# A change to a kernel

A Trainium2 kernel in Tile. Each change is traced through the code before it is run; then its result is given, and at the end why.

## The inputs

From the reference program:

~~~python
D_MODEL = 1024
BATCH = 1
SEQ = 1024
DEPTH = 1
CHUNK = 64
N_META = 16
Q_BLOCK = 128
EPS = 1e-6
NEG_INF = -1e30
ROPE_BASE = 10000.0
FOX_HEADS = 8
FOX_HEAD_DIM = D_MODEL // (2 * FOX_HEADS)
FOX_WIDTH = FOX_HEADS * FOX_HEAD_DIM
MLA_HEADS = 8
MLA_NOPE_DIM = 64
MLA_ROPE_DIM = 32
MLA_V_DIM = D_MODEL // (2 * MLA_HEADS)
MLA_Q_RANK = D_MODEL // 4
MLA_KV_RANK = D_MODEL // 8
MLA_QK_DIM = MLA_NOPE_DIM + MLA_ROPE_DIM
MLA_WIDTH = MLA_HEADS * MLA_V_DIM
D_MIX = FOX_WIDTH + MLA_WIDTH
IN_SPLITS = (FOX_WIDTH, FOX_WIDTH, FOX_WIDTH, FOX_HEADS, FOX_WIDTH,
             MLA_Q_RANK, MLA_KV_RANK, MLA_ROPE_DIM, MLA_WIDTH)
D_IN = sum(IN_SPLITS)
kernel_name = "hybrid_fox_mla_parallel_heads"
_drawn_inputs = setup_inputs
def setup_inputs(seed: int = 0) -> dict:
    key = jax.random.key(seed)
    ks = jax.random.split(key, 14)
    n = jax.random.normal
    f32 = jnp.float32
    return {
        "x": n(ks[0], (BATCH, SEQ, D_MODEL), f32),
        "meta": n(ks[1], (N_META, D_MODEL), f32),
        "norm_pre": 1.0 + 0.05 * n(ks[2], (DEPTH, D_MODEL), f32),
        "norm_post": 1.0 + 0.05 * n(ks[3], (DEPTH, D_MODEL), f32),
        "w_in": n(ks[4], (DEPTH, D_MODEL, D_IN), f32) * D_MODEL ** -0.5,
        "b_f": 2.0 + 0.5 * n(ks[5], (DEPTH, FOX_HEADS), f32),
        "q_norm": 1.0 + 0.05 * n(ks[6], (DEPTH, MLA_Q_RANK), f32),
        "w_uq": n(ks[7], (DEPTH, MLA_Q_RANK, MLA_HEADS * MLA_QK_DIM), f32) * MLA_Q_RANK ** -0.5,
        "kv_norm": 1.0 + 0.05 * n(ks[8], (DEPTH, MLA_KV_RANK), f32),
        "w_ukv": n(ks[9], (DEPTH, MLA_KV_RANK, MLA_HEADS * (MLA_NOPE_DIM + MLA_V_DIM)), f32) * MLA_KV_RANK ** -0.5,
        "w_out": n(ks[10], (DEPTH, D_MIX, D_MODEL), f32) * D_MIX ** -0.5,
    }
def setup_inputs(seed=0):
    import zlib
    import numpy as np
    out = dict(_drawn_inputs(seed))
    spreads = {}
    factors = {'q_norm': 5.054, 'kv_norm': 3.14}
    for name, (base, spread) in spreads.items():
        noise = np.random.default_rng([zlib.crc32(name.encode()), seed]).standard_normal(out[name].shape)
        drawn = base * np.exp(spread * noise) if base else spread * noise
        out[name] = __import__('jax').numpy.asarray(drawn.astype(out[name].dtype))
    for name, factor in factors.items():
        out[name] = (out[name] * factor).astype(out[name].dtype)
    return out
~~~

## The kernel

This version passes the check below.

~~~python
from collections import deque
from contextlib import ExitStack
from itertools import zip_longest
import concourse.bass as bass
import concourse.tile as tile
from concourse import mybir
from concourse._compat import with_exitstack
from concourse.masks import make_identity
F32 = mybir.dt.float32
F32R = mybir.dt.float32r
BF16 = mybir.dt.bfloat16
F16 = mybir.dt.float16
I32 = mybir.dt.int32
AF = mybir.ActivationFunctionType
ALU = mybir.AluOpType
AX = mybir.AxisListType
PSUM = bass.MemoryType.PSUM
DRAM = bass.MemoryType.DRAM
P = 128
D = 1024
S = 1024
NM = 16
L = NM + S
NC = D // P
NT = S // P
H = 8
HD = 64
EPS = 1e-6
MASKED = -(2.0**100)
PSCALE = 32768.0
CHUNKS = ((0, 346), (346, 346), (692, 348))
XA = NM + S // 2
XCHUNKS = ((0, 264), (264, 264), (XA, 512))
HALVES = ((0, 512), (512, 512))
COL_FQ, COL_FK, COL_FV, COL_F, COL_FG = 0, 512, 1024, 1536, 1544
COL_CQ, COL_CKV, COL_KR, COL_MG = 2056, 2312, 2440, 2472
@with_exitstack
def hybrid_kernel(ctx, tc, x, meta, norm_pre, norm_post, w_in, b_f, q_norm, w_uq, kv_norm, w_ukv, w_out,
                  rope_nat, rope_q, out):
    nc = tc.nc
    V, A, G, T, SY = nc.vector, nc.scalar, nc.gpsimd, nc.tensor, nc.sync
    def pool(name, bufs=1, space=None, side=None):
        kw = {}
        if space is not None:
            kw["space"] = space
        if side is not None:
            kw["side"] = side
        st = ExitStack()
        return st.enter_context(tc.tile_pool(name=name, bufs=bufs, **kw)), st
    dram, dram_st = pool("dram", space=DRAM)
    ctx.enter_context(dram_st)
    lat_d = dram.tile([2, 4, P, L], F32, name="lat_d")
    vm_d = dram.tile([NT + 1, P, H, 2, HD], F16, name="vm_d")
    og_d = dram.tile([8, P, S], F32, name="og_d")
    mg_d = dram.tile([4, P, S], F32, name="mg_d")
    cum_d = dram.tile([2, H, L], F32, name="cum_d")
    y_d = dram.tile([6, P, D], F32, name="y_d")
    const, const_st = pool("const")
    ctx.enter_context(const_st)
    ident = const.tile([P, P], F32, name="ident")
    make_identity(nc, ident)
    ident16 = const.tile([P, P], BF16, name="ident16")
    V.tensor_copy(ident16, ident)
    tri = const.tile([P, P], BF16, name="tri")
    G.memset(tri, 0.0)
    G.affine_select(tri, tri, pattern=[[-1, P]], compare_op=ALU.is_ge, fill=MASKED, base=0, channel_multiplier=1)
    blk = const.tile([P, 64], BF16, name="blk")
    G.memset(blk, 0.0)
    G.memset(blk[0:64, :], MASKED)
    zo = const.tile([P, 2], F32, name="zo")
    G.memset(zo, 0.0)
    G.memset(zo[64:65, 1:2], 1.0)
    G.memset(zo[96:97, 1:2], 1.0)
    def fill(eng, t, p0, p1, n, k):
        (A.copy if eng is A else eng.tensor_copy)(t[p0:p1, 0:n], zo[p0:p1, k : k + 1].to_broadcast([p1 - p0, n]))
    eps_t = const.tile([P, 1], F32, name="eps_t")
    V.memset(eps_t, EPS)
    tiny = const.tile([P, 1], F32, name="tiny")
    G.memset(tiny, 1e-30)
    ones16 = const.tile([P, P], BF16, name="ones16")
    G.memset(ones16, 1.0)
    inv_f = const.tile([P, 4], F32, name="inv_f")
    inv_m = const.tile([P, 4], F32, name="inv_m")
    gcol = const.tile([P, NC], F32, name="gcol")
    gq = const.tile([P, 2], F32, name="gq")
    gkv = const.tile([P, 1], F32, name="gkv")
    bf = const.tile([P, H], F32, name="bf")
    warm = const.tile([P, 1], F32, name="warm")
    A.activation(warm, eps_t, AF.Sqrt)
    V_pool, V_st = pool("vp", side="left")
    ctx.enter_context(V_st)
    Vt = V_pool.tile([P, NT + 1, H + 1, 2, HD], F16, name="Vt")
    xb_pool, xb_st = pool("xb", side="right")
    ctx.enter_context(xb_st)
    xBh = xb_pool.tile([P, NC, S // 2], F32R, name="xBh")
    xBl = xb_pool.tile([P, NC, S // 2], F32R, name="xBl")
    fw, fw_st = pool("fw", bufs=2, side="right")
    ctx.enter_context(fw_st)
    xa_pool, xat_st = pool("xat", side="right")
    xAh = xa_pool.tile([P, NC, XA], F32R, name="xAh")
    xAl = xa_pool.tile([P, NC, XA], F32R, name="xAl")
    def xT(lo, c, c0, n):
        t, o = (((xAh, xAl), 0), ((xBh, xBl), XA))[c0 >= XA]
        return t[lo][:, c, c0 - o : c0 - o + n]
    def split(raw, hi, lo, hi_eng, lo_eng):
        if hi_eng is A:
            A.copy(hi, raw)
        else:
            hi_eng.tensor_copy(hi, raw)
        lo_eng.tensor_tensor(lo, raw, hi.bitcast(F32), ALU.subtract)
    def rsqrt_mean(pl, ss, n, tag):
        sd = pl.tile([P, n], F32, name="sd", tag=f"sd{tag}", bufs=2)
        A.activation(sd, ss, AF.Sqrt, bias=eps_t)
        r0 = pl.tile([P, n], F32, name="r0", tag=f"r0{tag}", bufs=2)
        V.reciprocal(r0, sd)
        v = pl.tile([P, n], F32, name="v", tag=f"v{tag}", bufs=2)
        V.tensor_scalar(v, ss, EPS, -0.5, ALU.add, ALU.mult)
        V.tensor_tensor(v, v, r0, ALU.mult)
        V.tensor_tensor(v, v, r0, ALU.mult)
        r = pl.tile([P, n], F32, name="r", tag=f"r{tag}", bufs=2)
        V.scalar_tensor_tensor(r, v, 1.5, r0, ALU.add, ALU.mult)
        return r
    a2, a2_st = pool("a2", side="left")
    a1, a1_st = pool("a1", side="left")
    xa, xa_st = pool("xa", side="right")
    xs, xs_st = pool("xs", bufs=2, side="right")
    ps_a, ps_a_st = pool("ps_a", bufs=4, space=PSUM)
    ps_t, ps_t_st = pool("ps_t", bufs=4, space=PSUM)
    xTmh = xa.tile([P, NC, P], F32R, name="xTmh")
    xTml = xa.tile([P, NC, P], F32R, name="xTml")
    rnat = xa.tile([P, NT + 1, 64], F32, name="rnat")
    fnat = xa.tile([P, NT + 1, H], F32, name="fnat")
    W1 = 424
    w1h = a1.tile([P, NC, W1], F32R, name="w1h")
    w1l = a1.tile([P, NC, W1], F32R, name="w1l")
    w2h = a2.tile([P, NC, 512], F32R, name="w2h")
    w2l = a2.tile([P, NC, 512], F32R, name="w2l")
    wv = w_in[0].rearrange("(c p) n -> p c n", p=P)
    gB = xa.tile([P, D], F32, name="gB")
    wkv = w_ukv[0].rearrange("p (h k d) -> p k h d", k=2, d=HD)
    wv_h = xa.tile([P, H, HD], F32R, name="wv_h")
    wv_l = xa.tile([P, H, HD], F32R, name="wv_l")
    scale_f = xa.tile([P, 512], BF16, name="scale_f")
    scale_m = xa.tile([P, 512], BF16, name="scale_m")
    def load_ukv(k, hi, lo, pl, tag):
        raw = pl.tile([P, 2, H, HD], F32, name="wkr", tag=tag, bufs=2)[:, 0]
        SY.dma_start(raw, wkv[:, k], allow_slow_non_contiguous=True)
        V.tensor_scalar(raw, raw, gkv, None, ALU.mult)
        split(raw, hi, lo, A, V)
        return raw
    xts = {}
    def load_x(t):
        if t < 4:
            xt = xs.tile([P, D], F32, name=f"xt{t}", tag="xt")
        else:
            xt = fw.tile([P, D], F32, name=f"xt{t}", tag="wr", bufs=2)
        if t == 0:
            G.memset(xt[0:96, :], 0.0)
            SY.dma_start(xt[96:112, :], meta)
            SY.dma_start(xt[112:128, :], meta)
        else:
            SY.dma_start(xt, x[0, (t - 1) * P : t * P, :])
        xts[t] = xt
    raws = deque()
    def load_w(k, cols):
        pl, tag = ((fw, "wr"), (xa, "wr2"))[k % 2]
        raw = pl.tile([P, 2, 512], F32, name="wraw", tag=tag, bufs=2)
        o = 0
        for c0, n in cols:
            SY.dma_start(raw[:, :, o : o + n], wv[:, 2 * (k % 4) : 2 * (k % 4) + 2, c0 : c0 + n],
                         allow_slow_non_contiguous=True)
            o += n
        raws.append(raw)
    def load_w1(k):
        load_w(k, ((COL_CQ, 416), (COL_F, 8)))
    def load_w2(k):
        load_w(k, ((COL_FV, 512),))
    def split_w1(k):
        raw = raws.popleft()
        split(raw[:, :, 0:W1], w1h[:, 2 * k : 2 * k + 2, :], w1l[:, 2 * k : 2 * k + 2, :], A, V)
    def split_w2(k):
        raw = raws.popleft()
        split(raw, w2h[:, 2 * k : 2 * k + 2, :], w2l[:, 2 * k : 2 * k + 2, :], V, G)
        for c in range(2 * k, 2 * k + 2):
            sq = xa.tile([P, 512], BF16, name="sq", tag="sq", bufs=2)
            A.activation(sq, raw[:, c - 2 * k, :], AF.Square, scale=gcol[:, c : c + 1])
            T.matmul(wsum, ones16, sq, start=c == 0, stop=c == NC - 1)
    def xh(t, c):
        return xTmh[:, c, :] if t == 0 else xT(0, c, NM + (t - 1) * P, P)
    def xl(t, c):
        return xTml[:, c, :] if t == 0 else xT(1, c, NM + (t - 1) * P, P)
    def natural_groups(pss, wh, wl, lo, n, c0=0, c1=NC):
        for c in range(c0, c1):
            for t, ps in pss:
                o = ps[:, lo : lo + n]
                T.matmul(o, xh(t, c), wh[:, c, lo : lo + n], start=c == 0, stop=False)
                T.matmul(o, xh(t, c), wl[:, c, lo : lo + n], start=False, stop=False)
                T.matmul(o, xl(t, c), wh[:, c, lo : lo + n], start=False, stop=c == NC - 1)
    def norm(t):
        xt = xts[t]
        junk = xa.tile([P, D], BF16, name="junk", tag="vs", bufs=2)
        ss = xs.tile([P, 1], F32, name="ss", tag="ssx", bufs=2)
        A.activation(junk, xt, AF.Square, scale=D**-0.5, accum_out=ss)
        r = rsqrt_mean(xs, ss, 1, "x")
        V.scalar_tensor_tensor(xt, xt, r, gB, ALU.mult, ALU.mult)
    def turn(t):
        xt = xts.pop(t)
        for g in range(2):
            pt = ps_t.tile([P, 4, P], F32, name="pt", tag="pt")
            for k in range(4):
                c = 4 * g + k
                T.transpose(pt[:, k, :], xt[:, c * P : (c + 1) * P], ident)
            sl = slice(4 * g, 4 * g + 4)
            if t == 0:
                split(pt, xTmh[:, sl, :], xTml[:, sl, :], A, V)
                split(pt[:, :, 112:128], xAh[:, sl, 0:NM], xAl[:, sl, 0:NM], A, V)
            else:
                split(pt, xT(0, sl, NM + (t - 1) * P, P), xT(1, sl, NM + (t - 1) * P, P), A, V)
    def split_v(src, scale, hi, lo):
        vs = xa.tile([P, H, HD], F32, name="vs", tag="vs", bufs=2)
        V.tensor_tensor(vs, src.rearrange("p (h d) -> p h d", d=HD), scale.rearrange("p (h d) -> p h d", d=HD), ALU.mult)
        A.copy(hi, vs)
        G.tensor_tensor(lo, vs, hi, ALU.subtract)
    def column_scales(ss, n, scale):
        b = xa.tile([P, 512], F32, name="bound", tag="vs", bufs=2)
        A.activation(b, ss, AF.Sqrt, scale=float(n), bias=tiny)
        bits = b.bitcast(I32)
        V.tensor_scalar(bits, bits, 0x7F800000, None, ALU.bitwise_and)
        V.tensor_scalar(bits, bits, -1.0, float(268 << 23), ALU.mult, ALU.add)
        V.tensor_copy(scale, b)
    def inverse_scales(scale, inv):
        pt = ps_t.tile([P, 4], F32, name="pinv", tag="pt")
        for k in range(4):
            T.matmul(pt[:, k : k + 1], scale[:, k * P : (k + 1) * P], ident16[:, 0:1], start=True, stop=True)
        V.tensor_scalar(inv.bitcast(I32), pt.bitcast(I32), -1.0, float(254 << 23), ALU.mult, ALU.add)
    def psa(name):
        return ps_a.tile([P, 512], F32, name=name, tag="psa")
    def latents(t):
        ps = psa("ps1")
        lo = 256 if t == 0 else 0
        natural_groups([(t, ps)], w1h, w1l, lo, W1 - lo)
        latents_out(t, ps)
    def latents_out(t, ps):
        nt = xs.tile([P, 448], F32, name="nt", tag="nt", bufs=1)
        junk = xa.tile([P, D], BF16, name="junk2", tag="vs", bufs=2)
        ss = xs.tile([P, 2], F32, name="ss2", tag="ss2", bufs=2)
        if t > 0:
            A.activation(junk[:, 0:256], ps[:, 0:256], AF.Square, scale=1.0 / 16.0, accum_out=ss[:, 0:1])
        else:
            V.memset(ss[:, 0:1], 1.0)
        A.activation(junk[:, 0:128], ps[:, 256:384], AF.Square, scale=P**-0.5, accum_out=ss[:, 1:2])
        r = rsqrt_mean(xs, ss, 2, "l")
        if t > 0:
            V.tensor_scalar(nt[:, 0:256], ps[:, 0:256], r[:, 0:1], 96.0**-0.5, ALU.mult, ALU.mult)
        V.tensor_scalar(nt[:, 256:384], ps[:, 256:384], r[:, 1:2], None, ALU.mult)
        kr = xs.tile([P, 40], F32, name="kr", tag="kr", bufs=2)
        V.tensor_copy(kr, ps[:, 384:424])
        t1 = xs.tile([P, 32], F32, name="t1", tag="t1", bufs=2)
        G.tensor_tensor(t1, kr[:, 0:32], rnat[:, t, 0:32], ALU.mult)
        t2 = xs.tile([P, 32], F32, name="t2", tag="t2", bufs=2)
        G.tensor_tensor(t2[:, 0:16], kr[:, 16:32], rnat[:, t, 32:48], ALU.mult)
        G.tensor_tensor(t2[:, 16:32], kr[:, 0:16], rnat[:, t, 48:64], ALU.mult)
        G.tensor_tensor(nt[:, 384:416], t1, t2, ALU.add)
        G.tensor_tensor(nt[:, 416:448], t1, t2, ALU.add)
        G.tensor_copy(fnat[:, t, :], kr[:, 32:40])
        nts[t] = nt
    nts, lts = {}, {}
    def latents_T(t):
        nt = nts.pop(t)
        b0 = 2 if t == 0 else 0
        pt = ps_t.tile([P, 4, P], F32, name="pl", tag="pt")
        for b, c0 in ((0, 0), (1, 128), (2, 256), (3, 320)):
            if b >= b0:
                T.transpose(pt[:, b, :], nt[:, c0 : c0 + P], ident)
        lat = xs.tile([P, 2, 4, P], F32R, name="lat", tag="lat", bufs=1)
        split(pt[:, b0:, :], lat[:, 0, b0:, :], lat[:, 1, b0:, :], A, V)
        if t == 0:
            for k in range(2):
                SY.dma_start(lat_d[k, 2:4, :, 0:NM].rearrange("b p k -> p b k"), lat[:, k, 2:4, 112:128].bitcast(F32))
        else:
            SY.dma_start(lat_d[:, :, :, NM + (t - 1) * P : NM + t * P].rearrange("h b p k -> p h b k"), lat.bitcast(F32))
        lts[t] = lat[:, 0, 2, :], lat[:, 1, 2, :]
    def latents_V(t):
        lh, ll = lts.pop(t)
        pv = ps_a.tile([P, 512], F32, name="pv", tag="psa")
        T.matmul(pv, lh, wv_h.rearrange("p h d -> p (h d)"), start=True, stop=False)
        T.matmul(pv, lh, wv_l.rearrange("p h d -> p (h d)"), start=False, stop=False)
        T.matmul(pv, ll, wv_h.rearrange("p h d -> p (h d)"), start=False, stop=True)
        vm = xs.tile([P, H, 2, HD], F16, name="vm", tag="vm", bufs=1)
        split_v(pv, scale_m, vm[:, :, 0, :], vm[:, :, 1, :])
        SY.dma_start(vm_d[t], vm)
    def values_out(t, ps):
        split_v(ps, scale_f, Vt[:, t, 1 : H + 1, 0, :], Vt[:, t, 1 : H + 1, 1, :])
    def values(t):
        ps = psa("ps2")
        natural_groups([(t, ps)], w2h, w2l, 0, 512)
        values_out(t, ps)
    load_x(1)
    SY.dma_start(gB, norm_pre[0:1, :].to_broadcast([P, D]))
    load_x(2)
    for k in range(4):
        load_w1(k)
    SY.dma_start(gcol, norm_pre[0].rearrange("(c p) -> p c", p=P), allow_slow_non_contiguous=True)
    for k in range(4):
        load_w2(k)
    norm(1)
    norm(2)
    split_w1(0)
    split_w1(1)
    turn(1)
    split_w1(2)
    turn(2)
    split_w1(3)
    load_x(0)
    load_x(3)
    SY.dma_start(gkv, kv_norm[0].rearrange("(c p) -> p c", p=P), allow_slow_non_contiguous=True)
    SY.dma_start(gq, q_norm[0].rearrange("(c p) -> p c", p=P), allow_slow_non_contiguous=True)
    SY.dma_start(bf, b_f[0:1, :].to_broadcast([P, H]))
    SY.dma_start(rnat, rope_nat.rearrange("t p c -> p t c"))
    l1, l2 = psa("l1"), psa("l2")
    natural_groups([(1, l1), (2, l2)], w1h, w1l, 0, W1)
    wsum = ps_t.tile([P, 512], F32, name="wsum", tag="pt")
    split_w2(0)
    latents_out(1, l1)
    split_w2(1)
    v1, v2 = psa("v1"), psa("v2")
    vgs = [(1, v1), (2, v2)]
    natural_groups(vgs, w2h, w2l, 0, 512, 0, 2)
    latents_T(1)
    latents_out(2, l2)
    split_w2(2)
    natural_groups(vgs, w2h, w2l, 0, 512, 2, 4)
    norm(0)
    split_w2(3)
    norm(3)
    natural_groups(vgs, w2h, w2l, 0, 512, 4, 6)
    latents_T(2)
    turn(0)
    load_x(4)
    natural_groups(vgs, w2h, w2l, 0, 512, 6, 8)
    column_scales(wsum, D, scale_f)
    values_out(1, v1)
    values_out(2, v2)
    wvr = load_ukv(1, wv_h, wv_l, fw, "wr")
    usq = xa.tile([P, 512], BF16, name="usq", tag="sq", bufs=2)
    A.activation(usq, wvr.rearrange("p h d -> p (h d)"), AF.Square)
    latents(0)
    usum = ps_t.tile([P, 512], F32, name="usum", tag="pt")
    T.matmul(usum, ones16, usq, start=True, stop=True)
    column_scales(usum, P, scale_m)
    turn(3)
    latents_V(1)
    latents_V(2)
    inverse_scales(scale_f, inv_f)
    inverse_scales(scale_m, inv_m)
    order = [1, 2, 0] + list(range(3, NT + 1))
    load_x(5)
    for k in range(3, NT + 1):
        t = order[k]
        if k + 1 <= NT:
            norm(t + 1)
        latents(t)
        if k + 3 <= NT:
            load_x(t + 3)
        latents_T(order[k - 1])
        values(order[k - 1])
        if k + 1 <= NT:
            turn(t + 1)
        latents_V(order[k - 1])
    latents_T(NT)
    values(NT)
    latents_V(NT)
    FN = [P, NT + 1, H]
    z = xa.tile(FN, F32, name="z")
    V.tensor_tensor(z, fnat, bf.unsqueeze(1).to_broadcast(FN), ALU.add)
    na = xa.tile(FN, F32, name="na")
    V.scalar_tensor_tensor(na, z, -1.0, z, ALU.mult, ALU.min)
    ee = xa.tile(FN, F32, name="ee")
    A.activation(ee, na, AF.Exp)
    uu = xa.tile(FN, F32, name="uu")
    V.tensor_scalar(uu, ee, 1.0, None, ALU.add)
    lu = xa.tile(FN, F32, name="lu")
    A.activation(lu, uu, AF.Ln)
    V.scalar_tensor_tensor(ee, uu, 1.0, ee, ALU.subtract, ALU.subtract)
    V.reciprocal(uu, uu)
    V.tensor_tensor(ee, ee, uu, ALU.mult)
    V.tensor_tensor(lu, lu, ee, ALU.subtract)
    V.scalar_tensor_tensor(lu, z, 0.0, lu, ALU.min, ALU.subtract)
    A.activation(warm, lu[:, 0, 0:1], AF.Exp)
    a1_st.close()
    pad, pad_st = pool("pad", side="left")
    pad.tile([P, 8 * L - NC * D + 64], F32, name="pad")
    cu, cu_st = pool("cu", side="left")
    zt = cu.tile([H, L], F32, name="zt")
    for g in range(3):
        pf = ps_t.tile([P, 4, P], F32, name="pf", tag="pt")
        tt = [t for t in range(4 * g, 4 * g + 4) if t <= NT]
        for k, t in enumerate(tt):
            T.transpose(pf[0:H, k, :], lu[:, t, :], ident)
        if g == 0:
            A.copy(zt[:, 0:NM], pf[0:H, 0, 112:128])
        k0 = 1 if g == 0 else 0
        n = len(tt) - k0
        c0 = NM + (tt[k0] - 1) * P
        A.copy(zt[:, c0 : c0 + n * P], pf[0:H, k0 : k0 + n, :])
    ncum = cu.tile([H, L], F32, name="ncum")
    ones = cu.tile([H, L], F32, name="ones")
    G.memset(ones, 1.0)
    V.tensor_tensor_scan(ncum, ones, zt, 0.0, ALU.mult, ALU.subtract)
    chi = cu.tile([H, L], F32R, name="chi")
    clo = cu.tile([H, L], F32R, name="clo")
    split(ncum, chi, clo, V, V)
    for k, src in enumerate((chi, clo)):
        SY.dma_start(cum_d[k], src.bitcast(F32))
    ps_t_st.close()
    ps_a_st.close()
    xs_st.close()
    xa_st.close()
    cu_st.close()
    pad_st.close()
    a2_st.close()
    stp, stp_st = pool("stp", side="left")
    ctx.enter_context(stp_st)
    at, at_st = pool("at", side="left")
    ctx.enter_context(at_st)
    ps_g, ps_g_st = pool("ps_g", bufs=2, space=PSUM)
    ps_s, ps_s_st = pool("ps_s", bufs=2, space=PSUM)
    ps_1, ps_1_st = pool("ps_1", bufs=1, space=PSUM)
    ps_o, ps_o_st = pool("ps_o", bufs=1, space=PSUM)
    for st in (ps_g_st, ps_s_st, ps_1_st, ps_o_st):
        ctx.enter_context(st)
    NBLK = 2 * (NT + 1) + 2
    STEPS = ((7, 0), (6, 1), (5, 2), (4, 3))
    ST = [[stp.tile([P, L], F32R, name=f"st{b}{k}") for k in range(4)] for b in range(2)]
    jobs = deque()
    agenda = {}
    now = [0]
    evacs = deque()
    credit = [0.0]
    def later(n, fn):
        agenda.setdefault(now[0] + n, []).append(fn)
    class Operands:
        def __init__(self, kind, load, parts, first=0):
            self.kind, self.load, self.parts, self.first, self.loaded = kind, load, parts, first, None
    def add_job(head, cost, gen, operands=None):
        jobs.append((head, cost, gen, operands))
    def prepare():
        seen = {}
        for j in list(jobs)[:10]:
            o = j[3]
            if o is None:
                continue
            s = seen.setdefault(o.kind, [])
            if o not in s:
                s.append(o)
            k = s.index(o)
            if k < 3 - (o.kind == "q") and o.loaded is None and now[0] >= o.first:
                o.load()
                o.loaded = now[0]
            if k < 2 and o.loaded is not None and o.parts and (now[0] > o.loaded or j is jobs[0]):
                o.parts()
                o.parts = None
    def work(head, amount):
        credit[0] += amount
        prepare()
        while jobs and jobs[0][0] <= head and credit[0] > 0.0:
            prepare()
            c = next(jobs[0][2], None)
            if c is None:
                jobs.popleft()
                prepare()
            else:
                credit[0] -= c
    def evacuate():
        while evacs:
            evacs.popleft()()
    def evacuate_later(fn):
        evacuate()
        evacs.append(fn)
    avs = ps_o.tile([P, 2, 2, HD], F32, name="avs")
    LAG = 3
    NPH = 3
    phs = [at.tile([P, NBLK * P], F16, name=f"ph{k}", tag=f"ph{k}", bufs=1) for k in range(NPH)]
    for ph in phs:
        G.memset(ph, 0.0)
    def scores(i, passes, mask, mask_w, s1):
        W = NM + P * (i + 1)
        s3 = None
        if i < 3:
            sf = s1
            pieces = [(sf[:, 112 : 112 + W], 0, W)]
        else:
            s2 = ps_s.tile([P, 2, 512], F32, name="s2", tag="s2")
            sf = s2.rearrange("p a b -> p (a b)")
            pieces = [(s2[:, 0, 112:512], 0, 400), (s2[:, 1, 0 : min(512, W - 400)], 400, min(512, W - 400))]
        if i == NT - 1:
            s3 = s1[:, 384:512]
            pieces.append((s3, 912, P))
        for pi, (o, k0, w) in enumerate(pieces):
            last = pi == len(pieces) - 1
            for q, (sta, mov) in enumerate(passes):
                T.matmul(o, sta[:, i * P : (i + 1) * P], mov[:, k0 : k0 + w],
                         start=q == 0, stop=q == len(passes) - 1 and not last)
            if last:
                T.matmul(o[:, w - mask_w : w], ident16, mask, start=False, stop=True)
        return sf, s3
    def peaks(i, sf, s3):
        W = NM + P * (i + 1)
        nb = at.tile([P, 2], F32, name="nb", tag="nb", bufs=4)
        if s3 is None:
            V.tensor_reduce(nb[:, 0:1], sf[:, 112 : 112 + W], AX.X, ALU.max, negate=True)
        else:
            V.tensor_reduce(nb[:, 0:1], sf[:, 112:1024], AX.X, ALU.max, negate=True)
            V.tensor_reduce(nb[:, 1:2], s3, AX.X, ALU.max, negate=True)
            V.tensor_tensor(nb[:, 0:1], nb[:, 0:1], nb[:, 1:2], ALU.min)
        return nb
    def exponentials(i, sf, s3, nb, pr, sums):
        W = NM + P * (i + 1)
        if s3 is None:
            A.activation(pr, sf[:, 112 : 112 + W], AF.Exp, bias=nb[:, 0:1], accum_out=sums[:, i : i + 1])
        else:
            A.activation(pr[:, 0:912], sf[:, 112:1024], AF.Exp, bias=nb[:, 0:1], accum_out=sums[:, i : i + 1])
            A.activation(pr[:, 912:L], s3, AF.Exp, bias=nb[:, 0:1], accum_out=sums[:, NT : NT + 1])
    def high(i, pr, ph):
        W = NM + P * (i + 1)
        A.activation(ph[:, 112 : 112 + W], pr, AF.Copy, scale=PSCALE)
    def low(i, pr, ph):
        n = i + 1
        W = NM + P * n
        V.scalar_tensor_tensor(ph[:, P + P * n : P + 2 * P * n], pr[:, NM:W], PSCALE, ph[:, P : P + P * n],
                               ALU.mult, ALU.subtract)
        V.scalar_tensor_tensor(ph[:, 96:112], pr[:, 0:NM], PSCALE, ph[:, 112:128], ALU.mult, ALU.subtract)
    def weighted(av, i, pT, vh):
        n = i + 1
        avf = av.rearrange("p t d -> p (t d)")
        for j in range(n + 1):
            p0 = 96 if j == 0 else 0
            T.matmul(avf, pT[p0:P, j, :], Vt[p0:P, j, vh].rearrange("p t d -> p (t d)"), start=j == 0, stop=False)
        for j in range(1, n + 1):
            T.matmul(avf[:, 0:HD], pT[:, n + j, :], Vt[:, j, vh, 0], start=False, stop=j == n)
    def head_end(onat, hh, sums):
        V.tensor_tensor(sums[:, NT - 1 : NT], sums[:, NT - 1 : NT], sums[:, NT : NT + 1], ALU.add)
        rs = at.tile([P, NT], F32, name="rs", tag="rs", bufs=2)
        V.reciprocal(rs, sums[:, 0:NT])
        V.tensor_scalar(rs, rs, 0.5 / PSCALE, None, ALU.mult)
        o = onat[:, :, hh * HD : (hh + 1) * HD]
        G.tensor_tensor(o, o, rs.unsqueeze(2).to_broadcast([P, NT, HD]), ALU.mult)
    extras = {}
    gates = {}
    def pair_end(onat, inv, pr_i, dst=None):
        def half(z):
            ps = ps_g.tile([P, 512], F32, name="pso", tag="g")
            for k in range(4):
                T.transpose(ps[:, k * P : (k + 1) * P], onat[:, 4 * z + k, :], ident)
            og = at.tile([P, 512], F32, name="og", tag="og", bufs=2)
            V.scalar_tensor_tensor(og, ps, inv, gates[pr_i, z], ALU.mult, ALU.mult)
            if dst is None:
                SY.dma_start(og_d[pr_i][:, z * 512 : (z + 1) * 512], og)
            else:
                split(og, dst[0][:, z * 512 : (z + 1) * 512], dst[1][:, z * 512 : (z + 1) * 512], A, V)
        for z in range(2):
            extras[now[0] + 1 + z] = lambda z=z: half(z)
    def extra():
        fn = extras.pop(now[0], None)
        if fn is not None:
            fn()
    steps = {}
    def step(first):
        now[0] += 1
        n = now[0]
        if first is not None:
            (ia, ib), passes, mask, mask_w, sums = first[0:5]
            s1 = ps_1.tile([P, 512], F32, name="s1", tag="s1") if ib < 3 else None
            sc = [scores(i, passes, mask, mask_w, s1) for i in (ia, ib)]
            nbs = [peaks(i, *x) for i, x in zip((ia, ib), sc)]
            wa, wb = NM + P * (ia + 1), NM + P * (ib + 1)
            pr = at.tile([P, wa + wb], F32, name="pr", tag="pr", bufs=2)
            prs = pr[:, 0:wa], pr[:, wa : wa + wb]
            for i, x, nb, p in zip((ia, ib), sc, nbs, prs):
                exponentials(i, *x, nb, p, sums)
            b0 = (1 + 2 * (ia + 1)) * P
            ph = phs[n % NPH]
            steps[n] = dict(t=(ia, ib), pr=prs, ph=ph, phs=(ph, ph[:, b0:]), b0=b0 // P, rest=first[5:])
        evacuate()
        prev = steps.get(n - 1)
        if prev is not None:
            for i, p, h in zip(prev["t"], prev["pr"], prev["phs"]):
                low(i, p, h)
            prev["pT"] = at.tile([P, NBLK, P], F16, name="pT", tag="pT", bufs=3)
            SY.dma_start_transpose(prev["pT"], prev["ph"])
        if first is not None:
            for i, p, h in zip((ia, ib), prs, steps[n]["phs"]):
                high(i, p, h)
        for fn in agenda.pop(n, ()):
            fn()
        old = steps.pop(n - LAG, None)
        if old is not None:
            (ia, ib), o, pT = old["t"], old["b0"], old["pT"]
            vh, onat, hh, after = old["rest"]
            weighted(avs[:, 1], ia, pT[:, 0:o, :], vh)
            weighted(avs[:, 0], ib, pT[:, o:, :], vh)
            V.tensor_reduce(onat[:, ib : ia + 1 : ia - ib, hh * HD : (hh + 1) * HD], avs.rearrange("p i t d -> p i d t"),
                            AX.X, ALU.add)
            if after is not None:
                after()
    def run_head(head, vh, hh, passes, mask, mask_w, onat, after):
        sums = at.tile([P, NT + 1], F32, name="sums", tag="sums", bufs=2)
        def end():
            head_end(onat, hh, sums)
            if after is not None:
                after()
        total = sum(j[1] for j in jobs if j[0] == head)
        for k, tiles in enumerate(STEPS):
            step((tiles, passes, mask, mask_w, sums, vh, onat, hh, end if k == len(STEPS) - 1 else None))
            work(head, 0.6 * total / len(STEPS))
            extra()
            work(head, 0.4 * total / len(STEPS))
        credit[0] = 1e9
        work(head, 0.0)
        credit[0] = 0.0
        evacuate()
        assert not jobs or jobs[0][0] > head
    wvw = w_in[0].rearrange("(c p) n -> p c n", p=P)
    def load_w(segs, w):
        def load():
            raw = fw.tile([P, NC, P], F32, name="wr", tag="wr", bufs=2)
            o = 0
            for c0, n in segs:
                SY.dma_start(raw[:, :, o : o + n], wvw[:, :, c0 : c0 + n], allow_slow_non_contiguous=True)
                o += n
            w.append(raw)
        def parts():
            hi = fw.tile([P, NC, P], F32R, name="wh", tag="wh")
            lo = fw.tile([P, NC, P], F32R, name="wl", tag="wl")
            split(w[0], hi, lo, A, G)
            w[:] = hi, lo
        return Operands("w", load, parts)
    def chan_group(ps, w, c0, n):
        hi, lo = w
        for c in range(NC):
            T.matmul(ps[:, 0:n], hi[:, c, :], xT(0, c, c0, n), start=c == 0, stop=False)
            T.matmul(ps[:, 0:n], hi[:, c, :], xT(1, c, c0, n), start=False, stop=False)
            T.matmul(ps[:, 0:n], lo[:, c, :], xT(0, c, c0, n), start=False, stop=c == NC - 1)
            if c in (1, 3, 5):
                yield n / 400.0
    lp, lp_st = pool("lp", side="left")
    ck = [lp.tile([P, L], F32R, name=f"ck{k}") for k in range(2)]
    rq_t = lp.tile([P, S], F32, name="rq_t")
    wk_h = lp.tile([P, H, HD], F32R, name="wk_h")
    wk_l = lp.tile([P, H, HD], F32R, name="wk_l")
    def load_latent(dst, k, b, p0=0):
        SY.dma_start(dst.bitcast(F32), lat_d[k, b, p0:P, L - dst.shape[1] :])
    for b in range(2):
        QS, KS, Q2, K2 = ST[b]
        fill((A, V)[b], Q2, 64, 128, L, 1)
        fill((A, V)[b], K2, 64, 128, L, 0)
    def fox_proj(h):
        QS, KS, Q2, K2 = ST[h % 2]
        w = []
        def gen():
            for k in range(2):
                SY.dma_start(K2[64 + 32 * k : 65 + 32 * k, :].bitcast(F32), cum_d[k][h : h + 1, :])
            for c0, n in XCHUNKS:
                ps = ps_g.tile([P, 512], F32, name="psq", tag="g")
                yield from chan_group(ps, w, c0, n)
                q0 = max(c0, NM)
                qs = slice(q0 - NM, c0 + n - NM)
                pq = ps[0:64, q0 - c0 : n]
                pk = ps[64:128, 0:n]
                ks = slice(c0, c0 + n)
                A.activation(QS[0:64, qs], pq, AF.Copy, scale=0.125)
                A.activation(Q2[0:64, qs], pq, AF.Copy, scale=0.125)
                A.copy(KS[0:64, ks], pk)
                A.copy(KS[64:128, ks], pk)
                def evac(pq=pq, pk=pk, qs=qs, ks=ks):
                    V.scalar_tensor_tensor(QS[64:128, qs], pq, 0.125, QS[0:64, qs].bitcast(F32), ALU.mult, ALU.subtract)
                    V.tensor_tensor(K2[0:64, ks], pk, KS[0:64, ks].bitcast(F32), ALU.subtract)
                evacuate_later(evac)
                yield n / 400.0
        return 10.4, gen(), load_w(((COL_FQ + h * HD, HD), (COL_FK + h * HD, HD)), w)
    onat = None
    def gate_job(kind, p4, zs):
        w = []
        prep = load_w((((COL_FG, COL_MG)[kind == "m"] + p4 * P, P),), w)
        def gen():
            for z in zs:
                ps = ps_g.tile([P, 512], F32, name="psg", tag="g")
                yield from chan_group(ps, w, NM + 512 * z, 512)
                e = at.tile([P, 512], F32, name="ge", tag="ge", bufs=1)
                A.activation(e, ps, AF.Tanh, scale=0.5)
                if kind == "f":
                    def evac(e=e, ps=ps, z=z):
                        gates[p4, z] = g = at.tile([P, 512], F32, name="gate", tag="gate", bufs=3)
                        V.scalar_tensor_tensor(g, e, 1.0, ps, ALU.add, ALU.mult)
                else:
                    def evac(e=e, ps=ps, z=z):
                        V.scalar_tensor_tensor(e, e, 1.0, ps, ALU.add, ALU.mult)
                        SY.dma_start(mg_d[p4][:, 512 * z : 512 * z + 512], e)
                evacuate_later(evac)
                yield 1.3
        return 5.15 * len(zs), gen(), prep
    GATES = ((("f", 0, (0, 1)),), (("m", 0, (0,)), ("m", 1, (0,))), (("f", 1, (0, 1)),), (("m", 2, (0,)), ("m", 3, (0,))),
             (("f", 2, (0, 1)),), (("m", 0, (1,)),), (("f", 3, (0, 1)),))
    def fox_jobs(h):
        add_job(h, *fox_proj(h + 1))
        for g in GATES[h]:
            add_job(h, *gate_job(*g))
    add_job(-1, *fox_proj(0))
    fox_jobs(0)
    work(-1, 3.0)
    now[0] += 1
    work(-1, 1e9)
    credit[0] = 0.0
    evacuate()
    def mla_k(pair):
        def gen(c0, n):
            ps = ps_g.tile([P, 512], F32, name="psk", tag="g")
            hi = wk_h[:, 2 * pair : 2 * pair + 2, :].rearrange("p h d -> p (h d)")
            lo = wk_l[:, 2 * pair : 2 * pair + 2, :].rearrange("p h d -> p (h d)")
            T.matmul(ps[:, 0:n], hi, ck[0][:, c0 : c0 + n], start=True, stop=False)
            T.matmul(ps[:, 0:n], hi, ck[1][:, c0 : c0 + n], start=False, stop=False)
            T.matmul(ps[:, 0:n], lo, ck[0][:, c0 : c0 + n], start=False, stop=True)
            dst = [[t[0:64, c0 : c0 + n] for t in KS3[KSET[2 * pair + b]]] for b in range(2)]
            for b in range(2):
                A.copy(dst[b][0], ps[64 * b : 64 * b + 64, 0:n])
            def evac():
                for b in range(2):
                    V.tensor_tensor(dst[b][1], ps[64 * b : 64 * b + 64, 0:n], dst[b][0].bitcast(F32), ALU.subtract)
            evacuate_later(evac)
            yield 0.8
        return [(0.8, gen(c0, n), None) for c0, n in CHUNKS]
    wkr = []
    def load_wk():
        wkr.append(at.tile([P, 512], F32, name="wkr", tag="og", bufs=2).rearrange("p (h d) -> p h d", d=HD))
        SY.dma_start(wkr[0], wkv[:, 0], allow_slow_non_contiguous=True)
        SY.dma_start(rq_t, rope_q)
    def split_wk():
        V.tensor_scalar(wkr[0], wkr[0], gkv, None, ALU.mult)
        split(wkr[0], wk_h, wk_l, A, V)
    with tc.manual_schedule(engines={mybir.EngineType.PE}):
        for h in range(H - 1):
            pr_i, hh = divmod(h, 2)
            if h == H - 3:
                for k in range(2):
                    later(1 + k, lambda k=k: load_latent(ck[k], k, 2))
                later(3, load_wk)
                later(4, split_wk)
            if hh == 0:
                onat = at.tile([P, NT, P], F32, name="onat", tag="onat", bufs=2)
            if h < H - 2:
                fox_jobs(h + 1)
            else:
                add_job(H - 1, *gate_job("m", 1, (1,)))
                k0 = mla_k(0)
                add_job(H - 1, *k0[0])
            QS, KS, Q2, K2 = ST[h % 2]
            run_head(h, h + 1, hh, ((QS, KS), (Q2, K2)), tri, P, onat,
                     (lambda o=onat, p=pr_i: pair_end(o, inv_f[:, p : p + 1], p)) if hh else None)
        xat_st.close()
        mp, mp_st = pool("mp", side="right")
        cqh = mp.tile([P, 2, S], F32R, name="cqh")
        cql = mp.tile([P, 2, S], F32R, name="cql")
        KS3 = [(ST[0][2], ST[0][3]), (mp.tile([P, L], F32R, name="kh2"), mp.tile([P, L], F32R, name="kl2")),
               (ST[1][2], ST[1][3])]
        KSET = (0, 1, 2, 0, 1, 2, 1, 0)
        def load_values(t0, t1):
            for t in range(t0, t1):
                SY.dma_start(Vt[:, t, 0:H], vm_d[t])
        wqv = w_uq[0].rearrange("(c p) (h e) -> p c h e", p=P, e=96)
        def mla_q(h):
            QH, QL = ST[h % 2][0:2]
            w = []
            def load():
                raw = mp.tile([P, 2, P], F32, name="wqr", tag="wqr", bufs=1)
                SY.dma_start(raw[:, :, 0:96], wqv[:, :, h, :], allow_slow_non_contiguous=True)
                SY.dma_start(raw[:, :, 96:112], wqv[:, :, h, 80:96], allow_slow_non_contiguous=True)
                SY.dma_start(raw[:, :, 112:128], wqv[:, :, h, 64:80], allow_slow_non_contiguous=True)
                w.append(raw)
            def parts():
                raw = w[0]
                hi = mp.tile([P, 2, P], F32R, name="wqh", tag="wqh", bufs=2)
                lo = mp.tile([P, 2, P], F32R, name="wql", tag="wql", bufs=2)
                for c in range(2):
                    G.tensor_scalar(raw[:, c, :], raw[:, c, :], gq[:, c : c + 1], None, ALU.mult)
                split(raw, hi, lo, G, G)
                w[:] = hi, lo
            def gen(c0, n):
                hi, lo = w
                ps = ps_g.tile([P, 512], F32, name="psq", tag="g")
                for c in range(2):
                    T.matmul(ps, hi[:, c, :], cqh[:, c, c0 : c0 + n], start=c == 0, stop=False)
                    T.matmul(ps, hi[:, c, :], cql[:, c, c0 : c0 + n], start=False, stop=False)
                    T.matmul(ps, lo[:, c, :], cqh[:, c, c0 : c0 + n], start=False, stop=c == 1)
                def evac():
                    qt = mp.tile([P, 512], F32, name="qt", tag="qt", bufs=1)
                    V.tensor_tensor(qt, ps, rq_t[:, c0 : c0 + n], ALU.mult)
                    split(qt, QH[:, c0 : c0 + n], QL[:, c0 : c0 + n], A, G)
                evacuate_later(evac)
                yield 1.3
            o = Operands("q", load, parts)
            return [(1.3, gen(c0, n), o) for c0, n in HALVES]
        wo_v = w_out[0].rearrange("(c p) n -> p c n", p=P)
        def load_wo(c, hl):
            raw = fw.tile([P, 2, 512], F32, name="wor", tag="wr", bufs=2)
            SY.dma_start(raw, wo_v[:, c, :].rearrange("p (z n) -> p z n", z=2))
            def fn():
                hi, lo = (t[:, 2 * (c % 4) : 2 * (c % 4) + 2, :] for t in hl)
                split(raw, hi, lo, A, G)
                for z in range(2):
                    wos[c, z] = hi[:, z, :], lo[:, z, :]
            later(1, fn)
        def load_og(t, c0, n, first=0):
            ogs[t] = {}
            def load():
                raw = fw.tile([P, NC, P], F32, name="ogr", tag="wr", bufs=2)
                SY.dma_start(raw[:, 0:n, :], og_d[c0 : c0 + n, :, t * P : (t + 1) * P].rearrange("c p k -> p c k"))
                ogs[t]["raw"] = raw
            def parts():
                raw = ogs[t]["raw"]
                hi = fw.tile([P, NC, P], F32R, name="ogh", tag="wh", bufs=2)
                lo = fw.tile([P, NC, P], F32R, name="ogl", tag="wl", bufs=2)
                split(raw[:, 0:n, :], hi[:, 0:n, :], lo[:, 0:n, :], A, G)
                ogs[t].update({c0 + c: (hi[:, c, :], lo[:, c, :]) for c in range(n)})
            return Operands("w", load, parts, first)
        def out_group(ps, og, z, c0, c1, first, last):
            for c in range(c0, c1):
                (hi, lo), (wh, wl) = og[c], wos[c, z]
                T.matmul(ps, hi, wh, start=c == first, stop=False)
                T.matmul(ps, hi, wl, start=False, stop=False)
                T.matmul(ps, lo, wh, start=False, stop=c == last)
        wos = {}
        oo = {}
        ogs = {}
        late = {}
        NE = 4
        def early_out(t, z):
            def gen():
                ps = ps_g.tile([P, 512], F32, name="psy", tag="g")
                out_group(ps, ogs[t], z, 0, NE, 0, NE - 1)
                if t >= 6:
                    if z == 0:
                        late[t] = fin.tile([P, D], F32, name=f"late{t}")
                    A.copy(late[t][:, z * 512 : (z + 1) * 512], ps)
                else:
                    ys = at.tile([P, 512], F32, name="ys", tag="ys", bufs=1)
                    A.copy(ys, ps)
                    SY.dma_start(y_d[t][:, z * 512 : (z + 1) * 512], ys)
                yield 2.56
            if z == 0:
                oo[t] = load_og(t, 0, NE, 4 * H + 7)
            return 2.56, gen(), oo[t]
        def load_rope(s):
            for k in range(2):
                load_latent(KS3[s][k][64:P, :], k, 3, 64)
        def load_cq(c):
            for k in range(2):
                load_latent((cqh, cql)[k][:, c, :], k, c)
        for c in range(2):
            later(1, lambda c=c: load_cq(c))
        for s in range(2):
            later(2 + s, lambda s=s: load_rope(s))
        for k in range(3):
            later(4 + k, lambda k=k: load_values(3 * k, 3 * k + 3))
        q0, q1 = mla_q(0), mla_q(1)
        for j in (q0[0], k0[1], q0[1], k0[2], gate_job("m", 2, (1,))):
            add_job(H - 1, *j)
        for j in (gate_job("m", 3, (1,)), *q1):
            add_job(H, *j)
        QS, KS, Q2, K2 = ST[1]
        run_head(H - 1, H, 1, ((QS, KS), (Q2, K2)), tri, P, onat, lambda o=onat: pair_end(o, inv_f[:, 3:4], 3))
        load_rope(2)
        ojobs = deque((t, z) for t in range(NT) for z in range(2))
        NJOBS = (0, 1, 2, 2, 2, 2, 3, 4)
        og7 = ST[0][0], ST[0][1]
        for h in range(H):
            p4, hh = divmod(h, 2)
            if hh == 0:
                onat = at.tile([P, NT, P], F32, name="onatm", tag="onat", bufs=2)
            else:
                def load_gate(p4=p4):
                    for z in range(2):
                        gates[4 + p4, z] = g = at.tile([P, 512], F32, name="gatem", tag="gate", bufs=3)
                        SY.dma_start(g, mg_d[p4][:, z * 512 : (z + 1) * 512])
                later(3, load_gate)
            if h == 0:
                for c in range(4):
                    later(3 + c, lambda c=c: load_wo(c, (xBh, xBl)))
            if h == H - 1:
                lp_st.close()
                mp_st.close()
                fin, fin_st = pool("fin", side="right")
                ctx.enter_context(fin_st)
                wo2 = fin.tile([P, NC, 512], F32R, name="wo2h"), fin.tile([P, NC, 512], F32R, name="wo2l")
                for c in range(4, 8):
                    later(c // 2 - 1, lambda c=c: load_wo(c, wo2))
            g = h + 1
            if g < H:
                qs = mla_q(g + 1) if g < H - 1 else []
                ks = mla_k(g // 2 + 1) if g % 2 == 1 and g < H - 1 else []
                os = [early_out(*ojobs.popleft()) for _ in range(NJOBS[g])]
                if g == 1:
                    js = [qs[0], ks[0], qs[1], ks[1], ks[2]] + os
                else:
                    js = [j for group in zip_longest(qs, ks, os) for j in group if j is not None]
                for j in js:
                    add_job(H + g, *j)
            QH, QL = ST[h % 2][0:2]
            KH, KL = KS3[KSET[h]]
            last = (lambda o=onat, p=4 + p4: pair_end(o, inv_m[:, p - 4 : p - 3], p, og7 if p == 7 else None)) if hh else None
            run_head(H + h, h, hh, ((QH, KH), (QL, KH), (QH, KL)), blk, 64, onat, last)
    tl, tl_st = pool("tl", side="left")
    ctx.enter_context(tl_st)
    gpost = fin.tile([P, D], F32, name="gpost")
    SY.dma_start(gpost, norm_post[0:1, :].to_broadcast([P, D]))
    rows = {}
    slots = deque([(tl, "row", 1), (at, "onat", 2)] + [(at, "pr", 2)] * 2 + [(at, f"ph{k}", 1) for k in range(NPH)]
                  + [(at, "pT", 3)] * 3 + [(at, "onat", 2), (tl, "row", 1)] + [(at, "pr", 2)] * 2)
    def row(name):
        pl, tag, bufs = slots.popleft()
        w = {"row": D, "onat": D, "pr": 2 * NM + 9 * P}.get(tag, NBLK * P // 2)
        return pl.tile([P, w], F32, name=name, tag=tag, bufs=bufs)[:, 0:D]
    def load_rows(t):
        if t < 6:
            y1 = row("y1")
            SY.dma_start(y1, y_d[t])
        else:
            y1 = late[t]
        xr = row("xr")
        SY.dma_start(xr, x[0, t * P : (t + 1) * P, :])
        rows[t] = y1, xr
    def load_late(t):
        o = load_og(t, NE, 7 - NE)
        o.load()
        o.parts()
        ogs[t][7] = og7[0][:, t * P : (t + 1) * P], og7[1][:, t * P : (t + 1) * P]
        if t == order[-1]:
            pss[t] = [ps_g.tile([P, 512], F32, name="psf", tag="g") for _ in range(2)]
        else:
            ps = ps_s.tile([P, 2, 512], F32, name="psf", tag="s2")
            pss[t] = ps[:, 0, :], ps[:, 1, :], ps.rearrange("p a b -> p (a b)")
    def products(t, c0, c1):
        for z in range(2):
            out_group(pss[t][z], ogs[t], z, max(c0, NE), c1, NE, 7)
    def final(t, last):
        y1, xr = rows.pop(t)
        nh = 2 if last else 1
        w = D // nh
        ss = tl.tile([P, 2], F32, name="ssm", tag="ssm", bufs=2)
        for k in range(nh):
            sl = slice(k * w, (k + 1) * w)
            V.tensor_tensor(y1[:, sl], pss[t][k if last else 2], y1[:, sl], ALU.add)
            junk = at.tile([P, D], BF16, name="junkm", tag="ge", bufs=1)
            A.activation(junk[:, sl], y1[:, sl], AF.Square, scale=D**-0.5, accum_out=ss[:, k : k + 1])
        if nh == 2:
            V.tensor_tensor(ss[:, 0:1], ss[:, 0:1], ss[:, 1:2], ALU.add)
        r = rsqrt_mean(tl, ss[:, 0:1], 1, "y")
        for k in range(nh):
            sl = slice(k * w, (k + 1) * w)
            V.scalar_tensor_tensor(y1[:, sl], y1[:, sl], r, gpost[:, sl], ALU.mult, ALU.mult)
            (V if last else G).tensor_tensor(y1[:, sl], y1[:, sl], xr[:, sl], ALU.add)
            SY.dma_start(out[0, t * P : (t + 1) * P, sl], y1[:, sl])
    A.activation(warm, eps_t, AF.Sqrt)
    pss = {}
    order = (0, 1, 6, 7, 2, 3, 4, 5)
    for t in order[:2]:
        load_late(t)
    for t in order[:5]:
        load_rows(t)
    step(None)
    products(order[0], 0, 7)
    step(None)
    products(order[1], 0, 7)
    step(None)
    for _ in range(2):
        step(None)
        extra()
    for k, t in enumerate(order):
        products(t, 7 if k < 2 else 0, 8)
        final(t, t == order[-1])
        if k + 2 < NT:
            load_late(order[k + 2])
        if k + 5 < NT:
            load_rows(order[k + 5])
_INS = ['x', 'meta', 'norm_pre', 'norm_post', 'w_in', 'b_f', 'q_norm', 'w_uq', 'kv_norm', 'w_ukv', 'w_out']
def _rope_tables():
    import numpy as np
    pos = np.arange(L, dtype=np.float32)
    inv = (10000.0 ** (-np.arange(0, 32, 2, dtype=np.float64) / 32.0)).astype(np.float32)
    ang = (pos[:, None] * inv[None, :]).astype(np.float64)
    c, s = np.cos(ang).astype(np.float32), np.sin(ang).astype(np.float32)
    nat = np.concatenate([c, c, -s, s], axis=1)
    first = np.zeros((P, 64), np.float32)
    first[96:112] = nat[:NM]
    first[112:128] = nat[:NM]
    nat = np.concatenate([first[None], nat[NM:].reshape(NT, P, 64)], axis=0)
    ct, st = c[NM:].T, s[NM:].T
    q = np.concatenate([np.ones((64, S), np.float32), ct, ct, -st, st], axis=0)
    return np.ascontiguousarray(nat), np.ascontiguousarray(q)
def kernel(**inputs):
    import numpy as _np
    import concourse.bacc as _bacc
    from concourse.bass_utils import run_bass_kernel_spmd as _run
    nc = _bacc.Bacc("TRN2", target_bir_lowering=False, num_devices=1, dynamic_dma_scratch_size=512)
    arrays, args = {}, []
    nat, q = _rope_tables()
    for name, a in [(n, inputs[n]) for n in _INS] + [("rope_nat", nat), ("rope_q", q)]:
        a = _np.ascontiguousarray(a)
        arrays[f"in_{name}"] = a
        args.append(nc.dram_tensor(f"in_{name}", a.shape, mybir.dt.from_np(a.dtype), kind="ExternalInput").ap())
    o = nc.dram_tensor("out_0", (1, S, D), F32, kind="ExternalOutput").ap()
    with tile.TileContext(nc) as tc:
        hybrid_kernel(tc, *args, o)
    r = _run(nc, [arrays], core_ids=[0])
    return r.results[0]["out_0"]
~~~

## The check

Each version is built for the chip and then run in the instruction-level simulator with its race detector on. The run must end, and the outputs must be finite and agree with the reference within bounds. A version can fail by a data race, a semaphore race, a deadlock, NaN or inf, wrong values, a read of memory that it has not written, or a refusal by the build. The simulator fills memory that was never written with NaN and refuses most reads of bytes that still belong to an earlier tile. Tile gives a tile its slot at its first write; tiles of one tag take their slots in the order in which the code first writes them, while other ready work may be reordered; a deadlock over slots is found when the kernel is built.

## Change 1, to the kernel above

~~~diff
--- before.py
+++ after.py
@@ -563,6 +563,7 @@
     def extra():
         fn = extras.pop(now[0], None)
         if fn is not None:
+            evacuate()
             fn()
     steps = {}
     def step(first):
@@ -737,7 +738,7 @@
     def split_wk():
         V.tensor_scalar(wkr[0], wkr[0], gkv, None, ALU.mult)
         split(wkr[0], wk_h, wk_l, A, V)
-    with tc.manual_schedule(engines={mybir.EngineType.PE}):
+    with tc.manual_schedule(engines={mybir.EngineType.PE, mybir.EngineType.Activation, mybir.EngineType.DVE}):
         for h in range(H - 1):
             pr_i, hh = divmod(h, 2)
             if h == H - 3:
~~~

### Trace

1. Hunks.
- Hunk 1: `extra()` calls `evacuate()` before the queued `half(z)`. It moves pending `evac` closures (VectorE/ScalarE/GpSimd reads of a `ps_g` tile, tag "g", 2 slots) ahead of the `pso` transposes. No new tile.
- Hunk 2: the attention block pins ScalarE and VectorE to written order, as PE already was. GpSimd and SP stay free. Many tags with few slots are touched, among them "g" (2), "s2" (2), "s1" (1), "ge" (1), "gate" (3), "og" (2), "qt" (1), "ys" (1), "pr" (2), "pT" (3), "wr"/"wh"/"wl" (2).

2. The test. Data dependencies point backwards in written order. A cycle needs a tile's first write written before the last reader of its slot's holder. Most of the tags listed above are checked for that.

3. Tag "g" and hunk 1. Does a third "g" tile open while two earlier ones have unwritten readers? Job A calls `evacuate_later`; job B opens its `ps` and may stop at a `yield` inside `chan_group`; `pso` comes third and needs A's slot. Without hunk 1, VectorE would hold `og` (reads `pso`) before A's evac, while PE's `pso` waits for that evac. The new `evacuate()` writes A's evac first. B finishes after `pso`, whose readers are already written. Consecutive jobs: `evacuate_later` flushes the previous evac before the next group opens. This closes.

4. Tag "ge", `bufs=1`. The line order in `gate_job`: `e = at.tile(..."ge")`, `A.activation(e, ps, Tanh)`, then `evacuate_later(evac)`. For zs=(0,1), Tanh z=1 may be written before evac z=0 on VectorE, which reads the old `e`. ScalarE waits; does VectorE need any ScalarE work after that Tanh? No: `evacuate_later` writes evac z=0 immediately after, and earlier VectorE work depends only on earlier instructions. For kind "m" the reader is an SP DMA after the evac, unpinned. No cycle forms.

5. Tag "gate", `bufs=3`, written by VectorE, read by VectorE `og`. Timing: `now` is 1 before head 0, so head h runs steps 4h+2..4h+5. Head 1's last tiles (step 9) finish at step 12 (`LAG = 3`), so `extras[13]`, `extras[14]` read `gates[0,0]`, `gates[0,1]`. `fox_jobs(h)` tags jobs with head h: pair 0 gates are written in head 0 (two slots). Pair 1 gates are `GATES[2]`, head 2, steps 10..13: `gates[1,0]` takes slot three, `gates[1,1]` needs the slot of `gates[0,0]`, freed by `half(0)` at step 13.

6. Is the evac of `gates[1,1]` written before `half(0)`? Head 2 total is 10.4+10.3=20.7, 5.175 per step. Real yields: `fox_proj` 4×(0.66+0.66+1.28)=10.4. Gate per z: 3×1.28+1.3=5.14, two give 10.28. Credit granted before `extra()` of step 13: 3×5.175+0.6×5.175=18.63. Cumulative costs: 10.4, then z=0 ends 15.54; z=1: 16.82, 18.10, 19.38. At 18.10 credit is 0.53>0, so one more `next` runs to the third yield (19.38) and stops. The Tanh and `evacuate_later` of z=1 are not reached. Then `extra()` writes `half(0)`; z=1's evac follows at the head's closing `evacuate()`. Slot freed first. In that `extra()`, `pso` needs z=0's "g" slot: its `evacuate_later` ran at the `next` ending 15.54; grant through step 12 is 15.525, reached at 14.24<15.525, so in step 12, and step 13's `evacuate()` flushes it. Heads 4 and 6 repeat with the same totals (head 6's jobs come from `fox_jobs(6)` at h=5). Head 7 writes no gate; MLA gates are SP DMAs, `later(3)` at the head's third step, after both earlier halves.

7. Tag "qt", `bufs=1`: written by VectorE, read by `A.copy` and GpSimd inside the same evac; next write is later. "ys": writer ScalarE, reader SP. "og": `wkr` loaded at step 24, split at 25, between `half` calls at 22 and 29. All backwards.

8. "s2": step tiles (4,3) take both slots; readers `peaks`, `exponentials` of the earlier step are already written. "pr": step n reuses n−2, whose `low` was written in n−1. "pT": written at step n for n−1, reuses n−4, read by `weighted` at step n−1. `ST` and `avs` are fixed tiles with ordinary dependencies.

9. Weights. `prepare` splits only k<2 and runs after `popleft`, so `A.copy(hi)` into "wh" follows the matmuls of the holder. Loads (k<3, "wr" 2 slots) are SP DMAs; a third waits on a split written later, on ScalarE. Does ScalarE in between need that SP stream? SP is unpinned and reorderable; `load_wo` raws share "wr" and are split one step later, possibly behind a prefetched `ogr`. With k=0 and k=1 already split at that time, at most one unsplit raw holds a slot, leaving one for `wor`. With one `wor` per step this fits; two per step at h=7 meet few remaining jobs.

10. `manual_schedule` internals are not printed. Hunk 1 removes the one clear cycle; values are unchanged. The riskiest spot is `gates[1,1]`, closed by the credit stop at 19.38 before `extra()`, then "wr" sharing. A pass is expected, a slot deadlock the residual risk.

Verdict before the run: it passes the check (chance of passing: 66 in 100).

### Result

The version passed the check.

## Why change 1 passed

A near version deadlocked:

~~~text
DeadlockException: Deadlock detected!
Tile xr_6955 (needed by I-6956, InstDMACopy from kernel.py::929) is waiting for a slot of tag 'ph0' of pool 'at' (bufs=1); all of that tag's slots are held by ph0_1504.
Tile xr_6957 (needed by I-6958, InstDMACopy from kernel.py::929) is waiting for a slot of tag 'ph1' of pool 'at' (bufs=1); all of that tag's slots are held by ph1_1505.
Tile pso_2762 (needed by I-2763, InstMatmult from kernel.py::554) is waiting for a slot of tag 'g' of pool 'ps_g' (bufs=2); all of that tag's slots are held by psq_2726, psq_2755.
[cut]
~~~

From that version to this one:

~~~diff
--- before.py
+++ after.py
@@ -564,4 +564,5 @@
         fn = extras.pop(now[0], None)
         if fn is not None:
+            evacuate()
             fn()
     steps = {}
~~~

The weak place is tag "g" of `ps_g`, `bufs=2`. `extras[14]` runs `half(1)` in head 3's first step, with 0.6×20.7/4 = 3.105 credit. `fox_proj` finishes chunk 0 at 4×0.66 = 2.64 and leaves its `evac` pending. It then opens chunk 1's `psq` and stops at 3.30. `pso` is now the third "g" tile.

In the near version, the VectorE instruction that writes `og` from `pso` is written before that `evac`. PE's transpose waits for chunk 0's slot, the slot waits for `evac`, and `evac` sits behind `og` on the pinned VectorE.

The message shows this state: pso_2762 waits on psq_2726 and psq_2755. The id gaps fit. 29 is one tile, 24 matmuls and 4 ScalarE copies; 7 is one tile and 6 matmuls. The message names no step, but these gaps match the count for step 14; at step 22 the credit is 0.6×15.55/4 = 2.33, and the loop stops at 2.64 before a second `psq` opens. The `xr` waits on `ph0` and `ph1` are likely downstream. Such a deadlock is found at build and gives no program.

The rule comes from the code and the message: on a pinned engine, the last reader of a slot's holder must be written before work that needs the slot's next tile. The added `evacuate()` writes `evac` first. In the original kernel only PE was pinned, so VectorE could take `evac` ahead of `og`. Chip behaviour: not run.

The trace in hindsight. Step 3 decided it: it described this cycle and closed it with the new `evacuate()`. Step 1 is false in one point: in the `evac` closures only VectorE reads the `ps_g` tile, while ScalarE and GpSimd read `qt` in SBUF. Step 3's line on consecutive jobs does not hold for `early_out`, which calls no `evacuate_later`, so an earlier `evac` can still be pending when the group after it opens. Step 3 gave no numbers, and step 6 counted only step 13, where nothing is pending at `extra()`; step 14, where `evacuate()` matters, was never run by hand. Step 10 rightly called the cycle that hunk 1 removes the clear one, and the near run failed there, on "g"; the risk it ranked highest after that, `gates[1,1]`, did not occur. Step 9 rested on guesses: "already split at that time" and "few remaining jobs" (`NJOBS[7]` is 4, on two tiles). Steps 1, 2 and 9 assumed the meaning of the unprinted `manual_schedule`. The pass settles the "wr" and "gate" slot doubts for this build.

To carry over. When a change pins another engine to written order, take each tag with few slots and find the points where a deferred reader on that engine is still unwritten as a new tile of the tag opens. Run the credit loop with numbers at each such point, including the first step of a head.
